# A change to a kernel

A Trainium2 kernel in raw Bass. Each change is traced through the code before it is run; then its result is given, and at the end why.

## The inputs

From the reference program:

~~~python
D_MODEL = 1024
BATCH = 1
SEQ = 256
DEPTH = 1
MEM_LEN = 256
BLOCK = 128
WINDOW = 128
EPS = 1e-6
DA_HEADS = 8
DA_HEAD_DIM = 64
DA_V_DIM = 2 * DA_HEAD_DIM
WA_HEADS = 16
WA_KV_HEADS = 4
WA_HEAD_DIM = 64
XA_HEADS = 4
XA_HEAD_DIM = 256
N_BRANCH = 3
DA_QK_W = DA_HEADS * 2 * DA_HEAD_DIM
DA_V_W = DA_HEADS * DA_V_DIM
WA_Q_W = WA_HEADS * WA_HEAD_DIM
WA_KV_W = WA_KV_HEADS * WA_HEAD_DIM
XA_W = XA_HEADS * XA_HEAD_DIM
GATE_W = N_BRANCH * D_MODEL
IN_WIDTHS = (DA_QK_W, DA_QK_W, DA_V_W, WA_Q_W, WA_KV_W, WA_KV_W, XA_W, GATE_W)
IN_W = sum(IN_WIDTHS)
N_EXPERTS = 16
EC_FACTOR = 2
D_EXPERT = 2048
LAMBDA_STD = 0.1
DEPTH_2 = 2
N_MIXERS = 2
HEAD_DIM = 64
N_HEADS = D_MODEL // HEAD_DIM
MIX_WIDTH = N_HEADS * HEAD_DIM
N_KV_A = max(1, N_HEADS // 8)
N_KV_B = max(1, N_HEADS // 4)
MOBA_BLOCK = 256
MOBA_TOPK = 3
MOBA_Q_CHUNK = 16
ROPE_THETA = 10000.0
NORM_EPS = 1e-5
NEG = -1e30
N_LAYERS_A = (DEPTH_2 + 1) // 2
N_LAYERS_B = DEPTH_2 // 2
DEPTH_3 = 2
D_FF = 2816
def setup_inputs(seed=0):
    out = dict(first_inputs(seed))
    for name, value in second_inputs(seed + 1).items():
        if name != "x":
            out[name + "_2"] = value
    for name, value in third_inputs(seed + 2).items():
        if name != "x":
            out[name + "_3"] = value
    return out
def setup_inputs(seed=0):
    import zlib
    import numpy as np
    out = dict(_drawn_inputs(seed))
    spreads = {}
    factors = {'mem_norm_g': 2.672, 'da_lambda_k2': 4.067}
    for name, (base, spread) in spreads.items():
        noise = np.random.default_rng([zlib.crc32(name.encode()), seed]).standard_normal(out[name].shape)
        drawn = base * np.exp(spread * noise) if base else spread * noise
        out[name] = __import__('jax').numpy.asarray(drawn.astype(out[name].dtype))
    for name, factor in factors.items():
        out[name] = (out[name] * factor).astype(out[name].dtype)
    return out
~~~

## The kernel

This version passes the check below. Parts that the changes do not touch are left out, as marked.

~~~python
from contextlib import ExitStack
import numpy as np
import concourse.bass as bass
from concourse import mybir
F32 = mybir.dt.float32
FR = mybir.dt.float32r
ALU = mybir.AluOpType
ACT = mybir.ActivationFunctionType
AX = mybir.AxisListType
P = 128
T = 256
D = 1024
# ... lines 13 to 15 left out
SLOT_UNIT = {0: 32, 1: 34, 2: 36, 3: 38, 4: 0, 5: 2, 6: 4, 7: 6, 8: 8, 9: 10, 10: 28, 11: 30}
# ... lines 17 to 25 left out
def const_tables():
# ... lines 27 to 49 left out
    tt = p % 64
# ... lines 51 to 60 left out
    out["reset"] = np.tile((np.arange(T) % 64 != 0) * 1.0, (P, 1))
    sel = np.zeros((P, 8, 16))
    selt = np.zeros((P, 8, P))
# ... lines 64 to 82 left out
class Queue:
    def __init__(self, sem):
        self.sem = sem
# ... lines 86 to 88 left out
    def wait(self, toks):
        for t in toks:
# ... lines 91 to 95 left out
            key, sem, v = t
            if self.seen.get(key, 0) < v:
                self.seen[key] = v
                self.ops.append(lambda e, sem=sem, v=v: e.wait_ge(sem, v))
    def do(self, fn, *toks, inc=True):
        self.wait(toks)
        if not inc:
            self.ops.append(fn)
            return None
        self.n += 1
        self.ops.append(lambda e, fn=fn: fn(e).then_inc(self.sem, 1))
        return (id(self), self.sem, self.n)
    def now(self):
        return (id(self), self.sem, self.n) if self.n else None
# ... lines 110 to 112 left out
def MM(o, l, r, start, stop, skip=False):
    return lambda e: e.matmul(o, l, r, start=start, stop=stop, skip_group_check=skip)
def TR(o, i, ident):
    return lambda e: e.transpose(o, i, ident)
def TT(o, a, b, op):
    return lambda e: e.tensor_tensor(o, a, b, op)
def TS(o, a, s1, s2, op0, op1=None):
    if op1 is None:
        return lambda e: e.tensor_scalar(o, a, s1, None, op0)
    return lambda e: e.tensor_scalar(o, a, s1, s2, op0, op1)
def STT(o, a, s, b, op0, op1):
    return lambda e: e.scalar_tensor_tensor(out=o, in0=a, scalar=s, in1=b, op0=op0, op1=op1)
def CP(o, i):
    return lambda e: e.tensor_copy(o, i)
def RCP(o, i):
    return lambda e: e.reciprocal(o, i)
# ... lines 129 to 132 left out
def AC(o, i, f, **kw):
    return lambda e: e.activation(o, i, f, **kw)
def build(nc, A, out):
    with ExitStack() as ctx:
        def sb(name, cols):
            return ctx.enter_context(nc.sbuf_tensor(name, [P, cols], F32))
        def sem(name):
            return ctx.enter_context(nc.semaphore(name))
        af, ar = [], []
        for i in range(len(PARTS) - 1):
            n = (PARTS[i + 1] - PARTS[i]) * U
            with nc.sbuf_tensor("af%d" % i, [P, n], F32) as a:
                pass
            af.append(a)
            ar.append(ctx.enter_context(nc.sbuf_tensor("ar%d" % i, [P, n], FR)))
# ... lines 148 to 154 stand in the diff
        queues, n_out = emit(nc, A, out, mem, sems, ld_sem, plan, [])
        PE, DV, AT, PO, SP = queues
        blk = ctx.enter_context(nc.Block())
        @blk.sync
        def _(e):
            SP.play(e)
            e.wait_ge(sems["s_out"], n_out)
        @blk.tensor
        def _(e):
            PE.play(e)
        @blk.scalar
        def _(e):
            AT.play(e)
        @blk.vector
        def _(e):
            DV.play(e)
        @blk.gpsimd
        def _(e):
            PO.play(e)
def emit(nc, A, out, mem, sems, ld_sem, plan, seen_loads):
    if True:
# ... lines 176 to 182 stand in the diff
        def V(name, i=0):
            o = VEC[name][0] + i
            return vec[:, o:o + 1]
        def Vs(name, i, n):
            o = VEC[name][0] + i
            return vec[:, o:o + n]
# ... lines 189 to 198 left out
        def B(i, n=1):
            return unit_f(12 + 2 * i, 2 * n)
        def R(i, n=1):
            return unit_r(12 + 2 * i, 2 * n)
        WH = [unit_r(0, 2), unit_r(4, 2)]
        WL = [unit_r(2, 2), unit_r(6, 2)]
        XP = (unit_r(8, 2), unit_r(10, 2))
        def f_(ap):
            return ap.bitcast(F32)
        def F(ap, n=8):
            return ap.rearrange("p (f t) -> p f t", f=n)
        IDN = C("ident")
        bank_rel = [[] for _ in range(8)]
        class Banks:
            def __init__(self, ids):
                self.ids, self.i = ids, 0
            def get(self):
                b = self.ids[self.i % len(self.ids)]
                self.i += 1
                w = bank_rel[b]
                bank_rel[b] = []
                return b, w
        def free_bank(b, *toks):
            bank_rel[b] = list(toks)
# ... lines 223 to 229 left out
        def fill(parts):
# ... lines 231 to 234 left out
            base = unit_f(SLOT_UNIT[s], 2)
            for view, src in parts:
                def go(e, dst=view(base), src=src, q=ld_sem[s]):
                    e.dma_start(dst, src).then_inc(q, 16)
                SP.ops.append(go)
                ld_n[s] += 16
            return s, base, ("ld%d" % s, ld_sem[s], ld_n[s])
        def load(*parts):
            seen_loads.append(None)
            rq[0] += 1
            return fill(parts)
        def free_slot(s, *toks):
            slot_rel[s] = list(toks)
        def issue(i, n, parts):
            s, base, tl = fill(parts)
# ... lines 250 to 253 left out
            for h in range(2):
                c = h * step
                hi, lo, src = WH[j][:, c:c + step], WL[j][:, c:c + step], base[:, c:c + step]
# ... lines 257 to 274 left out
        def bar():
            return [q.now() for q in (PE, DV, AT, PO) if q.now()]
        def small(dst, src, g=0):
            def go(e, dst=dst, src=src, q=sems[("s_small", "s_small2")[g]]):
                e.dma_start(dst, src).then_inc(q, 16)
            AT.ops.append(go)
            ldc[g] += 16
        def first_x(e):
            e.dma_start(B(0), A["xT"]).then_inc(sems["s_small"], 16)
# ... lines 284 to 287 left out
        CONST = ("const", sems["s_small"], ldc[0])
# ... lines 289 to 296 left out
        CONST2 = ("const2", sems["s_small2"], ldc[1])
# ... lines 298 to 301 left out
        SM2 = sm[:, 768:1024]
        DB = Banks([0, 1])
        KB = Banks([0, 1, 2, 3, 4, 5, 6, 7])
# ... lines 305 to 319 left out
        def split(src, pair, k, *toks):
            hi, lo = (F(v, v.shape[1] // T)[:, k, :] for v in pair)
            a = AT.do(AC(hi, src, ACT.Copy), *toks)
            return [a, DV.do(TT(lo, src, f_(hi), ALU.subtract), a)]
        def staged(n, first, second, lag=2):
            a, r = [], []
            for f in range(n + lag):
                if f < n:
                    a.append(first(f))
                if f >= lag:
                    r.append(second(f - lag, a[f - lag]))
            return r
        def rms(src, tmp, dst, eps, g, banks, *toks, pair=None, pair_w=()):
            t = rstd_of(src, tmp, eps, banks, [list(toks)] * 4)
            pe = PE.now()
            def first(f):
                o = F(dst)[:, f, :]
                d = DV.do(STT(o, F(src)[:, f, :], g(f), RSTD, ALU.mult, ALU.mult), t, pe)
                return d if pair is None else (d, AT.do(AC(F(pair[0])[:, f, :], o, ACT.Copy), d, list(pair_w)))
            def second(f, d):
                if pair is None:
                    return [d]
                d, a = d
                hi, lo = (F(v)[:, f, :] for v in pair)
                return [a, DV.do(TT(lo, F(dst)[:, f, :], f_(hi), ALU.subtract), d, a)]
            return staged(8, first, second)
        def ln(y, tmp, dst, eps, g, b_, banks, ready, pair):
            b, w = banks.get()
            t = fmsum(F(y), 8, b, w, [ready[f // 2] for f in range(8)])
            mu = ps[:, b, 0:T].unsqueeze(1).broadcast_to((P, 2, T))
            r = []
            for j in range(4):
                v = F(y)[:, 2 * j:2 * j + 2, :]
                r.append(DV.do(TT(v, v, mu, ALU.subtract), t))
            free_bank(b, r[-1])
            t0 = r[-1]
            t = rstd_of(y, tmp, eps, banks, r)
            pe = PE.now()
# ... lines 358 to 370 stand in the diff
        def MM3(o, left, right, start, stop, *toks, inc=False, skip=False):
            (lh, ll), (rh, rl) = left, right
            PE.do(MM(o, lh, rh, start, False, skip), *toks, inc=False)
            PE.do(MM(o, lh, rl, False, False, skip), inc=False)
            return PE.do(MM(o, ll, rh, False, stop, skip), inc=inc)
        def both(pair, fn):
            return fn(pair[0]), fn(pair[1])
        def rdy(ready, k):
            return ready[k] if isinstance(ready, tuple) else ready
        def fm(x, wl, evac, ready, banks):
            wp, ends, jb = wl
            wp = both(wp, k_)
# ... lines 383 to 393 left out
        def run(g):
            last = None
            for last in g:
                pass
            return last
        def k_(ap, k=8):
            return ap.rearrange("p (k n) -> p k n", k=k)
        def wk(src, c0, n=256):
            return (lambda s: k_(s[:, 0:8 * n]), src.rearrange("(k p) n -> p k n", p=P)[:, :, c0:c0 + n])
        def proj_fm(x, src, c0, ncols, evac, ready, banks):
            for c in range(0, ncols, 256):
                yield from fm(x, split_load(2048, wk(src, c0 + c)), lambda bk, t, c=c: evac(c // 256, bk, t), ready, banks)
        def proj_tm(x, src, c0, ncols, evac, ready, banks):
            for c in range(0, ncols, 256):
                n = min(256, ncols - c)
                wp, ends, j = split_load(8 * n, wk(src, c0 + c, n))
                v = both(wp, k_)
                b, w = banks.get()
                for h in range(2):
                    for tt in range(2):
                        for k in range(4 * h, 4 * h + 4):
                            t = MM3(ps[:, b, tt * n:(tt + 1) * n], both(x, lambda u: u[:, k, tt * P:(tt + 1) * P]),
                                    both(v, lambda u: u[:, k, :]), k == 0 and tt == 0, k == 7, w, rdy(ready, k), ends[h],
                                    inc=(tt == 1 and k % 4 == 3), skip=True)
                    wfree[j][h] = [t]
                    if h == 1:
                        free_bank(b, *evac(c, ps[:, b, 0:2 * n].rearrange("p (t n) -> p t n", t=2), t))
                    yield t
# ... lines 422 to 450 left out
        def cp_act(dst, scale=None):
            def f(j, bk, t):
                n = bk.shape[1]
                kw = {} if scale is None else {"scale": scale}
                return [AT.do(AC(dst[:, 2 * j:2 * j + n, :], bk, ACT.Copy, **kw), t)]
            return f
        def cp_tm(dst):
            def f(c, bk, t):
                return [AT.do(AC(dst[:, :, c:c + bk.shape[2]], bk, ACT.Copy), t)]
            return f
        def to_tm(src, dst, banks, *toks):
            r = []
            first = True
# ... lines 464 to 591 left out
        def par(a, b, ra=1, rb=1):
            live, at = {0: a, 1: b}, [0, 0]
            while live:
                i = min(live, key=lambda i: (at[i] + 1) / (ra, rb)[i])
                at[i] += 1
                try:
                    next(live[i])
                except StopIteration:
                    del live[i]
# ... lines 601 to 619 left out
        H = both(XP, F)
        pr = lambda i, j: (R(i), R(j))
# ... lines 622 to 626 left out
        xtm = lambda b: b.rearrange("p (t n) -> p t n", t=2)
# ... lines 628 to 630 left out
        def first():
            yield from proj_fm(H, W1, 0, 1024, cp_act(F(daq), 0.125), t_h, DB)
# ... lines 633 to 676 left out
        def dense_a():
            yield from proj_fm(both(mp, F), WK, 0, 1024, cp_act(F(mk)), tm2, DB)
            yield from proj_tm(both(mp, F), WK, 1024, 1024, cp_tm(xtm(xaq)), tm2, DB)
            AT.wait([PE.now()])
# ... lines 681 to 708 left out
        def oda_split(j, bk, t):
            hi, lo = (F(v)[:, 2 * j:2 * j + 2, :] for v in op)
# ... lines 711 to 719 left out
        def branch(o, wname, ready, G, add):
            def ev(j, bk, t):
                g, dst = (F(v)[:, 2 * j:2 * j + 2, :] for v in (G, merged))
# ... lines 723 to 728 left out
        def dense_b():
            yield from gate(0, B(2))
            yield from branch(both(op, F), "w_da_o", tod, B(2), False)
            AT.wait([DV.now()])
# ... lines 733 to 774 left out
        def resid(j, bk, t, scale=None):
            d = X[:, 2 * j:2 * j + 2, :]
            if scale is None:
                return [DV.do(TT(d, bk, d, ALU.add), t)]
            return [DV.do(STT(d, d, scale, bk, ALU.mult, ALU.add), t)]
        run(proj_fm(both(mgp, F), A["w_out"], 0, 1024, resid, tmg, KB))
        t1 = bar()
        def finish(src):
            SP.wait(bar())
            def go(e, src=src):
                e.dma_start(out, src).then_inc(out_sem, 16)
            SP.ops.append(go)
        def fin():
            return (PE, DV, AT, PO, SP), 16
# ... lines 789 to 802 stand in the diff
            slots.append(i)
            free_slot(i, *tx4)
        h2 = B(1)
        th = rms(x, B(9), h2, 1e-6, lambda f: V("ffn_norm_g", f), KB, t1)
        H2T = xtm(B(2))
        s, base, tl = load((lambda q: q[:, 0:128].rearrange("p (k n) -> p k n", k=8),
                            A["w_router"].rearrange("(k p) n -> p k n", p=P)))
        wr = base[:, 0:128].rearrange("p (k n) -> p k n", k=8)
        b, w = KB.get()
        for tt in range(2):
            for k in range(8):
                t = PE.do(MM(ps[:, b, tt * 16:tt * 16 + 16], F(h2)[:, k, tt * P:(tt + 1) * P], wr[:, k, :], k == 0, k == 7),
# ... lines 815 to 833 left out
        for tt in range(2):
# ... lines 835 to 850 left out
        for tt in range(2):
# ... lines 852 to 891 left out
        for g in range(4):
            for q in range(4):
                ba, wa_ = EB.get()
                bu, wu = EB.get()
                for k in range(8):
                    for n, bb in (("w_exp_gate", ba), ("w_exp_up", bu)):
                        s, base, tl = load((lambda s: k_(s, 4),
                                            A[n][4 * g:4 * g + 4, k * P:(k + 1) * P, q * 512:(q + 1) * 512].rearrange("e p n -> p e n")))
                        for e in range(4):
                            c = (4 * g + e) * 32
                            t = PE.do(MM(ps[32 * e:32 * e + 32, bb, :], XE[:, k, c:c + 32], k_(base, 4)[:, e, :], k == 0, k == 7),
                                      tl, txe, wa_, wu, inc=e == 3)
                        free_slot(s, t)
                S1 = tw[:, (q % 2) * 512:(q % 2 + 1) * 512]
# ... lines 906 to 918 left out
            for k in range(16):
                for c in range(2):
                    s, base, tl = load((lambda s: k_(s, 4),
# ... lines 922 to 950 left out
        for l in range(2):
# ... lines 952 to 958 left out
            def rope(dst, j, ready, *toks):
# ... lines 960 to 965 left out
                ta = DV.do(TT(tmp, ps[:, b, :].rearrange("p (i t) -> p i t", t=T), sn, ALU.mult), t)
# ... lines 967 to 1001 left out
            tb = bar()
# ... lines 1003 to 1020 left out
        side(xw[:, 0:sum(CT[n] for n in LATE)], A["consts2"], bar())
        TMP, Y = B(1), B(2)
        FB, QB = Banks([0, 1, 2, 3]), Banks([4, 5, 6, 7])
        ALPHA = float((2 * 2) ** 0.25)
        ytok = [None] * 4
        def ynew(scale):
            def f(j, bk, t):
# ... lines 1028 to 1036 stand in the diff
            ap_ = (unit_r(18, 6)[:, 0:22 * T], unit_r(24, 6)[:, 0:22 * T])
            act = both(ap_, lambda v: F(v, 22))
            tfree = [[] for _ in range(4)]
            tst = bar()
            ta = []
            for c in range(11):
                G = tw[:, (c % 4) * 512:(c % 4 + 1) * 512].rearrange("p (i t) -> p i t", t=T)
                tk = []
                def ev0(bk, t):
                    tk.append(AT.do(AC(G, bk, ACT.Silu), t, tfree[c % 4]))
                    return tk
                def ev1(bk, t):
                    d = DV.do(TT(G, G, bk, ALU.mult), t, tk)
                    hi, lo = (v[:, 2 * c:2 * c + 2, :] for v in act)
                    a = AT.do(AC(hi, G, ACT.Copy), d, tst)
                    tfree[c % 4] = [a, DV.do(TT(lo, G, f_(hi), ALU.subtract), a)]
                    ta.extend([tfree[c % 4]] * 2)
                    return [d]
                for i, ev in enumerate((ev0, ev1)):
                    run(fm(H, split_load(2048, wk(src, i * 2816 + c * 256)), ev, ready, FB))
            run(acc_fm(act, 22, A["ffn_w_out_3"][l, idx], ynew(2 * ALPHA), tuple(ta), QB))
        def sgu(ready):
            ready = tuple(ready)
            tb = bar()
            VB, UB = B(5, 2), B(3, 2)
            U_, Vt = F(UB, 16), VB.rearrange("p (t n) -> p t n", t=2)
# ... lines 1063 to 1068 stand in the diff
                AT.do(AC(d, d, ACT.Gelu), t)
                return [t]
# ... lines 1071 to 1124 stand in the diff
        if STOP == 5:
            finish(x)
            return fin()
        sgu(tx)
        tx = norm3(0, 1, 1e-5)
        if STOP == 6:
            finish(x)
            return fin()
# ... lines 1133 to 1139 stand in the diff
        def rwkv():
            t0 = bar()
            S0, S1, S2_, S3 = (unit_f(u, 2) for u in (0, 2, 4, 6))
            DT = cst[:, NFIRST:NFIRST + BIG]
            XX = B(1)
            R_, K_, SG, A_, G_, VV = B(3), B(4), B(5), B(6), B(7), B(8)
# ... lines 1146 to 1165 stand in the diff
                    t = PE.do(MM(ps[0:n, b, 0:T], wv[:, k, :], xm[:, k, :], k == 0, k == 7),
                              *((w, t, tl) if k == 0 else ()), inc=k == 7)
# ... lines 1168 to 1178 stand in the diff
            s2, b2, tl2 = load((lambda q: q[0:64, 0:1024], A["rwkv_w2_3"]), (lambda q: q[0:64, 1024:2048], A["rwkv_a2_3"]))
            s4, b4, tl4 = load((lambda q: q[:, 0:1024], A["rwkv_g2_3"][0:P, :]), (lambda q: q[0:32, 1024:2048], A["rwkv_g2_3"][P:160, :]))
            fence()
            k8 = lambda v: v.rearrange("p (k n) -> p k n", k=8)
            z1, z2 = tw[0:64, 0:T], tw[0:64, T:2 * T]
            z3, z4 = tw[:, 2 * T:3 * T], tw[0:32, 3 * T:4 * T]
            def second(parts, j):
                b, w = FB.get()
                for i in range(2):
                    f = 2 * j + i
                    for n, (wv, z, t) in enumerate(parts):
# ... lines 1190 to 1246 stand in the diff
                    t = PE.do(MM(ps[:, b, tt * 16:tt * 16 + 16], F(S0)[:, f, tt * P:(tt + 1) * P], sel[:, f, :], f == 0, f == 7),
                              w, t, inc=f == 7)
            BON = RSTD[:, 0:32]
# ... lines 1250 to 1257 stand in the diff
            e_ = AT.do(AC(S1, S1, ACT.Exp, scale=cd), t)
# ... lines 1259 to 1265 stand in the diff
            AT_m, BT_m, KT_m = xtm(S0), xtm(S1), xtm(S2_)
            ttm = to_tm(F(KK), AT_m, QB, tall) + to_tm(F(BV), BT_m, QB, tall) + to_tm(F(K_), KT_m, QB, tall)
            def v4(m):
                return m.rearrange("p (t h i s) -> p t h i s", t=2, h=2, i=8)
            def pairs(left, right, mask, dst, banks):
                for tt in range(2):
                    for par_ in range(2):
                        b, w = banks.get()
                        for i in range(8):
                            for cp in range(2):
                                c0 = tt * P + cp * 64
                                rows = slice(64 * par_, 64 * par_ + 64)
                                t = PE.do(MM(ps[64 * cp:64 * cp + 64, b, i * 64:(i + 1) * 64], F(left)[rows, i, c0:c0 + 64],
                                             F(right)[rows, i, c0:c0 + 64], True, True),
                                          w, tall, inc=(i == 7 and cp == 1))
                        o = v4(dst)[:, tt, par_, :, :]
                        t = DV.do(TT(o, ps[:, b, :].rearrange("p (i s) -> p i s", i=8),
                                     C(mask).unsqueeze(1).broadcast_to((P, 8, 64)), ALU.mult), t, pairs_w)
                        free_bank(b, t)
                return t
            pairs_w = bar()
# ... lines 1287 to 1296 stand in the diff
            NM = tw
            t = DV.do(TT(m3(T_), m3(N_), bc("ml0"), ALU.mult), tp, ttm)
            t2 = DV.do(TT(m3(G), m3(NT), bc("mu0"), ALU.mult), tp, ttm)
# ... lines 1300 to 1305 stand in the diff
                    for h in range(2):
                        b, w = banks.get()
                        for i in range(8):
                            for cp in range(2):
                                rows = slice(64 * cp, 64 * cp + 64)
                                t = PE.do(MM(ps[rows, b, i * 64:(i + 1) * 64], left(tt, h, i)[rows, :], right(tt, h, i)[rows, :], True, True),
                                          w, *toks, q(tt, h) if q else [], inc=(i == 7 and cp == 1))
                        t = fn(tt, h, ps[:, b, :].rearrange("p (i s) -> p i s", i=8), t)
                        free_bank(b, t)
                        r.append(t)
                return r
            def at4(m):
                return lambda tt, h, i: v4(m)[:, tt, h, i, :]
            def vat(m):
# ... lines 1320 to 1326 stand in the diff
                nmdone = PE.now()
                if lev < 5:
                    tn = DV.do(TT(m3(NM[:, :]), m3(NT), bc("mu%d" % (lev + 1)), ALU.mult), nmdone)
                def add_to(m, *toks):
                    def f(tt, h, bk, t):
                        o = v4(m)[:, tt, h, :, :]
                        return DV.do(TT(o, o, bk, ALU.add), t, *toks)
                    return f
                if lev < 5:
# ... lines 1336 to 1343 stand in the diff
            for c in range(4):
                tt, cp = c // 2, c % 2
                b, w = QB.get()
                rows = slice(64 * cp, 64 * cp + 64)
                for i in range(8):
                    for h in range(2):
                        t = PE.do(MM(ps[64 * h:64 * h + 64, b, i * 64:(i + 1) * 64], vat(AT_m)(tt, h, i)[rows, :], at4(G)(tt, h, i)[rows, :], True, True),
                                  w, tG[2 * tt], tG[2 * tt + 1], inc=(i == 7 and h == 1))
                t = AT.do(AC(W1[:, :, c, :], ps[:, b, :].rearrange("p (i t) -> p i t", i=8), ACT.Copy), t, tinv)
                free_bank(b, t)
                tw1.append(t)
            Vm = xtm(VV)
# ... lines 1356 to 1364 left out
            SQ, YN, VB = Z, B(4), B(6)
# ... lines 1366 to 1395 left out
            for c in range(4):
                tt, cp = c // 2, c % 2
                rows = slice(64 * cp, 64 * cp + 64)
                tu, ty = [], []
# ... lines 1400 to 1425 left out
                for h in range(2):
                    w = bank_rel[4 + h]
                    for i in range(8):
                        t = PE.do(MM(ps[rows, 4 + h, i * 64:(i + 1) * 64], at4(RBT)(tt, h, i)[rows, :], Us[rows, h, i, :], True, True),
                                  w, tu, inc=i == 7)
# ... lines 1431 to 1442 left out
            def gated(j, bk, t):
                t = DV.do(TT(F(R_)[:, 2 * j:2 * j + 2, :], bk, F(G_)[:, 2 * j:2 * j + 2, :], ALU.mult), t)
                q = split(F(R_)[:, 2 * j:2 * j + 2, :], XP, slice(2 * j, 2 * j + 2), t)
                r.extend([q, q])
                return [t]
            tw0 = bar()
            wfree[0], wfree[1] = [tw0, tw0], [tw0, tw0]
            to_fm(xtm(YN), gated, QB, tgn_done)
            run(proj_fm(H, A["rwkv_w_o_3"], 0, 1024, ynew(ALPHA), tuple(r), FB))
        rwkv()
        tx = norm3(1, 1, 1e-5)
        if STOP == 8:
# ... lines 1455 to 1461 stand in the diff
def kernel(**inputs):
    import concourse.bacc as _bacc
    from concourse.bass_utils import run_bass_kernel_spmd as _run
    I = {n: np.asarray(a) for n, a in inputs.items()}
    nc = _bacc.Bacc("TRN2", target_bir_lowering=False, num_devices=1)
    arrays, A = {}, {}
    def give(name, a):
        a = np.ascontiguousarray(a)
        arrays["in_" + name] = a
        A[name] = nc.dram_tensor("in_" + name, a.shape, mybir.dt.from_np(a.dtype), kind="ExternalInput").ap()
# ... lines 1472 to 1497 left out
~~~

## The check

Each version is built for the chip and then run in the instruction-level simulator with its race detector on. The run must end, and the outputs must be finite and agree with the reference within bounds. A version can fail by a data race, a semaphore race, a deadlock, NaN or inf, wrong values, a read of memory that it has not written, or a refusal by the build. The simulator fills memory that was never written with NaN and refuses most reads of bytes that still belong to an earlier tile.

## Change 1, to the kernel above

~~~diff
--- before.py
+++ after.py
@@ -148,7 +148,7 @@
         mem = dict(af=af, ar=ar, cst=sb("cst", NCONST), vec=sb("vec", NVEC), xw=sb("xw", 3 * 1024),
                    ptw=sb("ptw", 1024), tw=sb("tw", 4 * 512), sm=sb("sm", 1024),
                    ps=ctx.enter_context(nc.psum_tensor("ps", [P, 8, 512], F32)))
-        sems = {n: sem(n) for n in ("s_pe", "s_dve", "s_act", "s_pool", "s_sp", "s_small", "s_small2", "s_out", "s_side")}
+        sems = {n: sem(n) for n in ("s_pe", "s_dve", "s_act", "s_pool", "s_sp", "s_small", "s_small2", "s_out", "s_side", "s_side2")}
         ld_sem = [sem("s_ld%d" % i) for i in range(NSLOT)]
         plan = []
         emit(nc, A, out, mem, sems, ld_sem, None, plan)
@@ -176,7 +176,7 @@
         af, ar, cst, vec, xw, ptw, tw, sm, ps = (mem[n] for n in ("af", "ar", "cst", "vec", "xw", "ptw", "tw", "sm", "ps"))
         PE, DV, AT, PO, SP = (Queue(sems[n]) for n in ("s_pe", "s_dve", "s_act", "s_pool", "s_sp"))
         ld_n = [0] * NSLOT
-        out_sem, side_sem = sems["s_out"], sems["s_side"]
+        out_sem, side_sem = sems["s_out"], (sems["s_side"], sems["s_side2"])
         ldc = [0, 0]
         def C(name):
             return (xw if name in LATE else cst)[:, COFF[name]:COFF[name] + CT[name]]
@@ -358,13 +358,15 @@
             def first(f):
                 s, o = F(tmp)[:, f, :], F(dst)[:, f, :]
                 a = DV.do(STT(s, F(y)[:, f, :], g(f), RSTD, ALU.mult, ALU.mult), t, pe)
-                h = AT.do(AC(F(pair[0])[:, f, :], s, ACT.Identity, bias=b_(f)), a)
+                h = AT.do(AC(F(pair[0])[:, f, :], s, ACT.Identity, bias=b_(f)), a) if pair else None
                 if f % 2:
                     c = DV.do(TS(o, s, b_(f), None, ALU.add), a, t0)
                 else:
                     c = AT.do(AC(o, s, ACT.Identity, bias=b_(f)), a, t0)
                 return c, h
             def second(f, ch):
+                if pair is None:
+                    return [ch[0]]
                 hi, lo = (F(v)[:, f, :] for v in pair)
                 return [*ch, DV.do(TT(lo, F(dst)[:, f, :], f_(hi), ALU.subtract), *ch)]
             return staged(8, first, second)
@@ -789,14 +791,14 @@
         if STOP == 1:
             finish(x)
             return fin()
-        sd = [0]
-        def side(dst, src, *toks):
+        sd = [0, 0]
+        def side(dst, src, *toks, g=0):
             PO.wait(toks)
             def go(e, dst=dst, src=src):
-                e.dma_start(dst, src).then_inc(side_sem, 16)
+                e.dma_start(dst, src).then_inc(side_sem[g], 16)
             PO.ops.append(go)
-            sd[0] += 16
-            return ("side", side_sem, sd[0])
+            sd[g] += 16
+            return ("side%d" % g, side_sem[g], sd[g])
         fence()
         tx4 = bar()
         for i in range(4, 11):
@@ -1028,9 +1030,9 @@
                 ytok[j] = DV.do(STT(F(Y)[:, 2 * j:2 * j + 2, :], X[:, 2 * j:2 * j + 2, :], scale, bk, ALU.mult, ALU.add), t)
                 return [ytok[j]]
             return f
-        def norm3(l, i, eps):
+        def norm3(l, i, eps, pair=XP):
             return ln(Y, TMP, x, eps, lambda f: V("ln_g_3", (3 * l + i) * 8 + f), lambda f: V("ln_b_3", (3 * l + i) * 8 + f),
-                      FB, list(ytok), XP)
+                      FB, list(ytok), pair)
         def ffn(l, idx, ready):
             ready = tuple(ready)
             src = A["ffn_w_in_3"][l, idx]
@@ -1063,6 +1065,11 @@
             side(B(7), A["b_in_v"].partition_broadcast(P), tb)
             side(B(8), A["sgu_ln_g_3"].partition_broadcast(P))
             ts_ = side(B(9), A["sgu_ln_b_3"].partition_broadcast(P))
+            side(B(1), A["spT"], g=1)
+            tl = side(B(2), A["b_sp"].partition_broadcast(P), g=1)
+            sp, bs = (B(i).rearrange("p (g t) -> p g t", g=16) for i in (1, 2))
+            tm = PO.do(lambda e: e.affine_select(out=sp, in_=sp, compare_op=ALU.is_ge, fill=0.0, base=0,
+                                                 pattern=[[0, 16], [1, P]], channel_multiplier=-1), tl)
             def ev_v(c, bk, t):
                 d = Vt[:, :, c:c + 256]
                 t = DV.do(TT(d, bk, B(7)[:, c:c + 256].unsqueeze(1).broadcast_to((P, 2, 256)), ALU.add), t, ts_)
@@ -1071,54 +1078,61 @@
             def ev_u(j, bk, t):
                 for i in range(2):
                     r = AT.do(AC(U_[:, 2 * j + i, :], bk[:, i, :], ACT.Gelu, bias=V("sgu_b_in_3", 2 * j + i)), t)
+                utok.append(r)
                 return [r]
             run(proj_tm(H, A["sgu_w_in_3"], 2048, 2048, ev_v, ready, FB))
             tv = bar()
             stt = SM2[:, 0:48].rearrange("p (t c s) -> p t c s", t=2, c=4)
             mvv = SM2[:, 48:52].rearrange("p (t c) -> p t c", t=2)
-            for tt in range(2):
-                for c in range(4):
-                    t = DV.do(lambda e, o=stt[:, tt, c, :], i=Vt[:, tt, c * 512:(c + 1) * 512]: e.bn_stats(o, i), tv)
-                t = DV.do(lambda e, o=mvv[:, tt, :], i=stt[:, tt, :, :]: e.bn_aggr(o, i), t)
             rs = SM2[:, 52:54]
-            t = DV.do(TS(rs, mvv[:, :, 1], 1e-5, None, ALU.add), t)
-            t = AT.do(AC(rs, rs, ACT.Sqrt), t)
-            t = DV.do(RCP(rs, rs), t)
-            for tt in range(2):
-                d = Vt[:, tt, :]
-                a = DV.do(TS(d, d, mvv[:, tt, 0:1], rs[:, tt:tt + 1], ALU.subtract, ALU.mult), t)
-                a = DV.do(TT(d, d, B(8), ALU.mult), a)
-                tv = DV.do(TT(d, d, B(9), ALU.add), a)
-            run(proj_fm(H, A["sgu_w_in_3"], 0, 2048, ev_u, ready, FB))
-            s, base, tl = load((lambda q: q, A["spT"]))
-            sb_, base2, tl2 = load((lambda q: q, A["b_sp"].partition_broadcast(P)))
-            sp = base.rearrange("p (g t) -> p g t", g=16)
-            bs = base2.rearrange("p (g t) -> p g t", g=16)
+            vdone = []
+            def v_norm():
+                t = tv
+                for tt in range(2):
+                    for c in range(4):
+                        t = DV.do(lambda e, o=stt[:, tt, c, :], i=Vt[:, tt, c * 512:(c + 1) * 512]: e.bn_stats(o, i), tv)
+                    t = DV.do(lambda e, o=mvv[:, tt, :], i=stt[:, tt, :, :]: e.bn_aggr(o, i), t)
+                    yield
+                t = DV.do(TS(rs, mvv[:, :, 1], 1e-5, None, ALU.add), t)
+                t = AT.do(AC(rs, rs, ACT.Sqrt), t)
+                yield
+                t = DV.do(RCP(rs, rs), t)
+                for tt in range(2):
+                    for c in range(2):
+                        q = slice(c * 1024, c * 1024 + 1024)
+                        d = Vt[:, tt, q]
+                        a = DV.do(TS(d, d, mvv[:, tt, 0:1], rs[:, tt:tt + 1], ALU.subtract, ALU.mult), t)
+                        a = DV.do(TT(d, d, B(8)[:, q], ALU.mult), a)
+                        vdone.append(DV.do(TT(d, d, B(9)[:, q], ALU.add), a))
+                        yield
             uh, ul = F(R(7, 2), 16), F(R(3, 2), 16)
-            tm = PO.do(lambda e: e.affine_select(out=sp, in_=sp, compare_op=ALU.is_ge, fill=0.0, base=0,
-                                                 pattern=[[0, 16], [1, P]], channel_multiplier=-1), tl)
-            tu = bar()
             fr = [[], []]
             r = []
-            for j in range(8):
+            utok = []
+            def spatial(j):
                 b, w = FB.get()
                 for i in range(2):
                     for c in range(2):
                         g = 2 * j + i
                         t = PE.do(MM(ps[:, b, i * T + c * P:i * T + (c + 1) * P], Vt[:, c, g * P:(g + 1) * P], sp[:, g, :], True, True),
-                                  *((w, tv, tm) if i + c == 0 else ()), inc=i + c == 2)
+                                  *((w, vdone, tm) if i + c == 0 else ()), inc=i + c == 2)
                 tmp = tw[:, (j % 2) * 512:(j % 2 + 1) * 512].rearrange("p (i c t) -> p i c t", i=2, c=2)
                 t = DV.do(TT(tmp, ps[:, b, :].rearrange("p (i c t) -> p i c t", i=2, c=2),
-                             bs[:, 2 * j:2 * j + 2, :].unsqueeze(2).broadcast_to((P, 2, 2, P)), ALU.add), t, tl2, fr[j % 2])
+                             bs[:, 2 * j:2 * j + 2, :].unsqueeze(2).broadcast_to((P, 2, 2, P)), ALU.add), t, tl, fr[j % 2])
                 free_bank(b, t)
-                u = U_[:, 2 * j:2 * j + 2, :]
                 g_ = tmp.rearrange("p i c t -> p i (c t)")
-                t = DV.do(TT(g_, u, g_, ALU.mult), t, tu)
-                a = AT.do(AC(uh[:, 2 * j:2 * j + 2, :], g_, ACT.Copy), t)
+                t = DV.do(TT(g_, U_[:, 2 * j:2 * j + 2, :], g_, ALU.mult), t, utok[j])
+                a = AT.do(AC(uh[:, 2 * j:2 * j + 2, :], g_, ACT.Copy), t, vdone)
                 fr[j % 2] = [a, DV.do(TT(ul[:, 2 * j:2 * j + 2, :], g_, f_(uh[:, 2 * j:2 * j + 2, :]), ALU.subtract), a)]
-                r += [fr[j % 2]] * 2
-            free_slot(s, *bar())
-            free_slot(sb_, *bar())
+                r.extend([fr[j % 2]] * 2)
+            def dense_u():
+                n = 0
+                for _ in proj_fm(H, A["sgu_w_in_3"], 0, 2048, ev_u, ready, FB):
+                    n += 1
+                    if n > 8:
+                        spatial(n - 9)
+                    yield
+            par(dense_u(), v_norm(), 17, 16)
             run(acc_fm((uh, ul), 16, A["sgu_w_out_3"], ynew(ALPHA), tuple(r), QB))
         ffn(0, 0, tx)
         tx = norm3(0, 0, 4e-5)
@@ -1133,7 +1147,7 @@
         ffn(0, 1, tx)
         tx = norm3(0, 2, 4e-5)
         ffn(1, 0, tx)
-        norm3(1, 0, 4e-5)
+        norm3(1, 0, 4e-5, None)
         if STOP == 7:
             finish(x)
             return fin()
@@ -1146,20 +1160,19 @@
             ta = DV.do(TT(F(XX)[:, :, 1:T], X[:, :, 0:T - 1], X[:, :, 1:T], ALU.subtract), t0)
             tb = DV.do(TS(F(XX)[:, :, 0:1], X[:, :, 0:1], -1.0, None, ALU.mult), t0)
             txx = [ta, tb]
-            nxm = [0]
-            xm_free = [list(t0), list(t0)]
-            def mixed(m, two=True):
-                i = nxm[0] % 2
-                nxm[0] += 1
-                d = (B(2), B(9))[i]
-                r = []
-                pe = PE.now()
-                for f in range(8):
+            PA, PB = pr(5, 6), pr(7, 9)
+            S3m = B(4)
+            def mixed(m, d, w, pair=None):
+                def first(f):
                     t = DV.do(STT(F(d)[:, f, :], F(XX)[:, f, :], V("rwkv_mu_3", 8 * m + f), X[:, f, :], ALU.mult, ALU.add),
-                              txx, xm_free[i])
-                    r.append(split(F(d)[:, f, :], XP, f, t, pe) if two else t)
-                xm_free[i] = list(r[-1]) if two else []
-                return (i, F(d), t) if not two else tuple(r)
+                              txx, w)
+                    return (t, AT.do(AC(F(pair[0])[:, f, :], F(d)[:, f, :], ACT.Copy), t, w)) if pair else t
+                def second(f, t):
+                    if not pair:
+                        return t
+                    hi, lo = (F(v)[:, f, :] for v in pair)
+                    return [t[1], DV.do(TT(lo, F(d)[:, f, :], f_(hi), ALU.subtract), *t)]
+                return tuple(staged(8, first, second))
             def lora(xm, t, wv, tl, n, func, dst):
                 b, w = FB.get()
                 for k in range(8):
@@ -1168,11 +1181,18 @@
                 q = AT.do(AC(dst, ps[0:n, b, 0:T], func), t)
                 free_bank(b, q)
                 return t, q
-            run(proj_tm(H, A["rwkv_w_rkv_3"][2], 0, 1024, cp_tm(xtm(VV)), mixed(2), FB))
-            run(proj_fm(H, A["rwkv_w_rkv_3"][0], 0, 1024, cp_act(F(R_)), mixed(0), FB))
-            run(proj_fm(H, A["rwkv_w_rkv_3"][1], 0, 1024, cp_act(F(K_)), mixed(1), FB))
+            m2 = mixed(2, B(2), t0, XP)
+            gv = proj_tm(H, A["rwkv_w_rkv_3"][2], 0, 1024, cp_tm(xtm(VV)), m2, FB)
+            next(gv)
+            m0 = mixed(0, S3m, t0, PA)
+            run(gv)
+            pv_done = bar()
+            gr = proj_fm(both(PA, F), A["rwkv_w_rkv_3"][0], 0, 1024, cp_act(F(R_)), m0, FB)
+            next(gr)
+            m1 = mixed(1, B(2), pv_done, PB)
+            run(gr)
+            run(proj_fm(both(PB, F), A["rwkv_w_rkv_3"][1], 0, 1024, cp_act(F(K_)), m1, FB))
             tdn = bar()
-            xm_free = [tdn, tdn]
             kv_ = lambda n: A[n].rearrange("(k p) n -> p k n", p=P)
             s1, b1, tl1 = load((lambda q: k_(q[:, 0:512]), kv_("rwkv_w1_3")), (lambda q: k_(q[:, 512:1024]), kv_("rwkv_a1_3")))
             s3, b3_, tl3 = load((lambda q: k_(q[:, 0:1280]), kv_("rwkv_g1_3")))
@@ -1190,57 +1210,65 @@
                         t = PE.do(MM(ps[:, b, i * T:(i + 1) * T], wv[:, f * P:(f + 1) * P], z, n == 0, n == len(parts) - 1),
                                   w, t, tl2, tl4, inc=n == len(parts) - 1)
                 return b, t
-            for m, wv, z, func, w2, bias, dst in ((3, b1[:, 0:512], z1, ACT.Tanh, b2[0:64, 0:1024], "rwkv_w0_3", SG),
-                                                  (4, b1[:, 512:1024], z2, ACT.Copy, b2[0:64, 1024:2048], "rwkv_a0_3", A_)):
-                i, xm, t = mixed(m, False)
-                tp, t = lora(xm, t, k8(wv), tl1, 64, func, z)
-                xm_free[i] = [tp]
+            tside = [("side0", side_sem[0], sd[0])]
+            KK, BV = B(2), B(9)
+            sel = C("sel").rearrange("p (f h) -> p f h", f=8)
+            selt = C("selt").rearrange("p (f m) -> p f m", f=8)
+            def first_of(m, d, w, wv, z, func):
+                xm = mixed(m, d, w)
+                return lora(F(d), list(xm), k8(wv), tl1, 64, func, z)
+            def second_of(w2, z, t, bias, dst):
                 for j in range(4):
                     b, t2 = second([(w2, z, t)], j)
                     for i in range(2):
                         r = AT.do(AC(F(dst)[:, 2 * j + i, :], ps[:, b, i * T:(i + 1) * T], ACT.Sigmoid, bias=V(bias, 2 * j + i)), t2)
                     free_bank(b, r)
-            i, xm, t = mixed(5, False)
+                return r
+            p3, t3_ = first_of(3, S0, tdn, b1[:, 0:512], z1, ACT.Tanh)
+            p4, t4_ = first_of(4, S3, tdn, b1[:, 512:1024], z2, ACT.Copy)
+            tsg = second_of(b2[0:64, 0:1024], z1, t3_, "rwkv_w0_3", SG)
+            tas = second_of(b2[0:64, 1024:2048], z2, t4_, "rwkv_a0_3", A_)
+            for f in range(8):
+                t = DV.do(TS(F(KK)[:, f, :], F(K_)[:, f, :], V("rwkv_k_k_3", f), None, ALU.mult), tdn)
+            t = AT.do(AC(BV, KK, ACT.Square), t, tdn)
+            xm5 = list(mixed(5, S0, [p3]))
+            b, w = FB.get()
+            for f in range(8):
+                t = PE.do(MM(ps[0:16, b, 0:T], sel[:, f, :], F(BV)[:, f, :], f == 0, f == 7), w, t, tside, inc=f == 7)
+            tsq = t
+            n16 = SM2[0:16, 0:T]
+            t = AT.do(AC(n16, ps[0:16, b, 0:T], ACT.Sqrt), t)
+            free_bank(b, t)
+            t = DV.do(TS(n16, n16, 1e-12, None, ALU.max), t)
+            tn16 = DV.do(RCP(n16, n16), t)
+            for f in range(8):
+                t2 = DV.do(lambda e, o=F(S1)[:, f, :], i=F(SG)[:, f, :]: e.tensor_tensor_scan(o, C("reset"), i, 0.0, ALU.mult, ALU.add),
+                           tsg, tdn, tside)
             g1 = k8(b3_[:, 0:1280])
-            tp, ta = lora(xm, t, g1[:, :, 0:P], tl3, P, ACT.Sigmoid, z3)
-            tp, tb = lora(xm, t, g1[:, :, P:160], tl3, 32, ACT.Sigmoid, z4)
+            tp, ta = lora(F(S0), xm5, g1[:, :, 0:P], tl3, P, ACT.Sigmoid, z3)
+            tp, tb = lora(F(S0), xm5, g1[:, :, P:160], tl3, 32, ACT.Sigmoid, z4)
+            tk = []
             for j in range(4):
-                b, t2 = second([(b4[:, 0:1024], z3, ta), (b4[0:32, 1024:2048], z4, tb)], j)
-                r = AT.do(AC(F(G_)[:, 2 * j:2 * j + 2, :], ps[:, b, :].rearrange("p (i t) -> p i t", t=T), ACT.Copy), t2)
+                b, w = FB.get()
+                for i in range(2):
+                    t = PE.do(MM(ps[:, b, i * T:(i + 1) * T], selt[0:16, 2 * j + i, :], n16, True, True), w, tn16, inc=i == 1)
+                d = F(KK)[:, 2 * j:2 * j + 2, :]
+                t = DV.do(TT(d, d, ps[:, b, :].rearrange("p (i t) -> p i t", t=T), ALU.mult), t)
+                free_bank(b, t)
+                tk.append(t)
+            for j in range(4):
+                b, t = second([(b4[:, 0:1024], z3, ta), (b4[0:32, 1024:2048], z4, tb)], j)
+                r = AT.do(AC(F(G_)[:, 2 * j:2 * j + 2, :], ps[:, b, :].rearrange("p (i t) -> p i t", t=T), ACT.Copy), t)
                 free_bank(b, r)
             free_slot(s1, PE.now())
             for s_ in (s2, s3, s4):
                 free_slot(s_, PE.now())
-            tc = bar() + [("side", side_sem, sd[0])]
-            KK, BV = B(2), B(9)
-            for f in range(8):
-                t = DV.do(TS(F(KK)[:, f, :], F(K_)[:, f, :], V("rwkv_k_k_3", f), None, ALU.mult), tc)
-            t = AT.do(AC(BV, KK, ACT.Square), t, tc)
-            sel = C("sel").rearrange("p (f h) -> p f h", f=8)
-            selt = C("selt").rearrange("p (f m) -> p f m", f=8)
-            b, w = FB.get()
-            for f in range(8):
-                t = PE.do(MM(ps[0:16, b, 0:T], sel[:, f, :], F(BV)[:, f, :], f == 0, f == 7), w, t, tc, inc=f == 7)
-            n16 = SM2[0:16, 0:T]
-            t = AT.do(AC(n16, ps[0:16, b, 0:T], ACT.Sqrt), t)
-            free_bank(b, t)
-            t = DV.do(TS(n16, n16, 1e-12, None, ALU.max), t)
-            t = DV.do(RCP(n16, n16), t)
-            tk = []
-            for j in range(4):
-                b, w = FB.get()
-                for i in range(2):
-                    t2 = PE.do(MM(ps[:, b, i * T:(i + 1) * T], selt[0:16, 2 * j + i, :], n16, True, True), w, t, inc=i == 1)
-                d = F(KK)[:, 2 * j:2 * j + 2, :]
-                t2 = DV.do(TT(d, d, ps[:, b, :].rearrange("p (i t) -> p i t", t=T), ALU.mult), t2)
-                free_bank(b, t2)
-                tk.append(t2)
-            t = DV.do(TT(BV, KK, A_, ALU.mult), tk, PE.now())
+            t = DV.do(TT(BV, KK, A_, ALU.mult), tk, tsq, tas)
             for f in range(8):
                 t = DV.do(TS(F(A_)[:, f, :], F(A_)[:, f, :], -1.0, V("rwkv_k_a_3", f), ALU.add, ALU.mult), t)
             tK = DV.do(STT(K_, A_, 1.0, K_, ALU.add, ALU.mult), t)
             for f in range(8):
-                t = DV.do(STT(F(S0)[:, f, :], F(R_)[:, f, :], V("rwkv_r_k_3", f), F(K_)[:, f, :], ALU.mult, ALU.mult), tK)
+                t = DV.do(STT(F(S0)[:, f, :], F(R_)[:, f, :], V("rwkv_r_k_3", f), F(K_)[:, f, :], ALU.mult, ALU.mult), tK, tp)
             b, w = FB.get()
             for tt in range(2):
                 for f in range(8):
@@ -1250,8 +1278,6 @@
             BON_t = DV.do(CP(BON, ps[:, b, 0:32]), t)
             free_bank(b, BON_t)
             cd = -float(np.exp(-0.5))
-            for f in range(8):
-                t2 = DV.do(lambda e, o=F(S1)[:, f, :], i=F(SG)[:, f, :]: e.tensor_tensor_scan(o, C("reset"), i, 0.0, ALU.mult, ALU.add), tK)
             t = DV.do(TT(SG, S1, SG, ALU.subtract), t2)
             c = AT.do(AC(S2_, S1, ACT.Exp, scale=-cd), t2)
             a = AT.do(AC(SG, SG, ACT.Exp, scale=cd), t)
@@ -1259,7 +1285,7 @@
             t2 = DV.do(TT(BV, BV, S2_, ALU.mult), c)
             t3 = DV.do(TT(K_, K_, S2_, ALU.mult), c, tK)
             t1 = DV.do(STT(KK, KK, -1.0, SG, ALU.mult, ALU.mult), a)
-            t4 = DV.do(TT(R_, R_, S1, ALU.mult), e_, PE.now())
+            t4 = DV.do(TT(R_, R_, S1, ALU.mult), e_)
             PC = RSTD[:, 32:64].rearrange("p (f c) -> p f c", f=8)
             t5 = DV.do(CP(PC, S1.rearrange("p (f c t) -> p f c t", f=8, c=4)[:, :, :, 63]), e_)
             tall = [t1, t2, t3, t4, t5]
@@ -1287,10 +1313,9 @@
             N_, NT, A2T, RBT, RKT = S3, DT, B(1), B(5), B(6)
             pairs(KK, BV, "low", N_, FB)
             pairs(BV, KK, "upp", NT, FB)
-            pairs(K_, KK, "upp", A2T, FB)
-            pairs(BV, R_, "uppi", RBT, FB)
-            pairs(K_, R_, "uppi", RKT, FB)
-            tp = bar()
+            pairs(K_, KK, "upp", A2T, KB)
+            pairs(K_, R_, "uppi", RKT, KB)
+            tp = PE.now()
             T_, G, XS = B(2), B(4), B(9)
             bc = lambda n: C(n).unsqueeze(1).broadcast_to((P, 32, 64))
             m3 = lambda v: v.rearrange("p (a s) -> p a s", s=64)
@@ -1300,6 +1325,8 @@
             tn = DV.do(TT(m3(NM[:, :]), m3(NT), bc("mu1"), ALU.mult), tp)
             tT = [DV.do(TT(m3(T_), m3(T_), bc("eye64"), ALU.add), t)] * 4
             tG = [DV.do(TT(m3(G), m3(G), bc("eye64"), ALU.add), t2)] * 4
+            pairs(BV, R_, "uppi", RBT, KB)
+            gread = PE.now()
             def blk(left, right, banks, fn, *toks, q=None):
                 r = []
                 for tt in range(2):
@@ -1320,7 +1347,6 @@
                 return lambda tt, h, i: m[:, tt, (2 * i + h) * 64:(2 * i + h) * 64 + 64]
             def of(*lists):
                 return lambda tt, h: [v[2 * tt + h] for v in lists]
-            gread = []
             for lev in range(1, 6):
                 tX = blk(at4(NM), at4(T_), KB,
                          lambda tt, h, bk, t: AT.do(AC(v4(XS)[:, tt, h, :, :], bk, ACT.Copy), t, gread), tn, q=of(tT))
@@ -1336,8 +1362,8 @@
                     tT = blk(at4(G), at4(XS), KB, add_to(T_, nmdone), q=of(tG, tX))
                 tG = blk(at4(XS), at4(G), KB, add_to(G), q=of(tG, tX))
                 gread = PE.now()
-            tgn = side(tw[:, 0:1024], A["rwkv_gn_g_3"].partition_broadcast(P), nmdone)
-            tgn = side(tw[:, 1024:2048], A["rwkv_gn_b_3"].partition_broadcast(P))
+            tgn = side(tw[:, 0:1024], A["rwkv_gn_g_3"].partition_broadcast(P), nmdone, g=1)
+            tgn = side(tw[:, 1024:2048], A["rwkv_gn_b_3"].partition_broadcast(P), g=1)
             tinv = [nmdone]
             W1 = S3.rearrange("p (i c t) -> p i c t", i=8, c=4)
             tw1 = []
@@ -1455,7 +1481,7 @@
             finish(x)
             return fin()
         ffn(1, 1, tx)
-        norm3(1, 2, 4e-5)
+        norm3(1, 2, 4e-5, None)
         finish(x)
         return fin()
 _VEC_SRC = list(VEC)
~~~

### Trace

1. Hunks in order.
- `sems` gains `s_side2`; `side_sem` becomes a pair.
- `ln`: with `pair` None there is no hi copy and `second` returns `[ch[0]]`.
- `side(..., g=0)` counts per semaphore, with keys `side0` and `side1`.
- `norm3` gains `pair`.
- `sgu`: `spT` and `b_sp` go to B(1), B(2) by `side` g=1; `affine_select` moves up; `v_norm`, `spatial`, `dense_u` run under `par(..., 17, 16)`.
- `mixed` takes a destination, a wait and a pair; PA = R(5),R(6); PB = R(7),R(9); `S3m` = B(4).
- LoRA, kk norm and scan are reordered over S0, S1, S3, B(2), B(9).
- `t4` loses a PE wait; `pairs` uses KB; `tp` becomes `PE.now()`; the RBT pairs move after the T_/G set-up; `tgn` uses g=1; two `norm3` calls pass None.

2. `ln` with None. `first` writes `s`, then `o` on DV or AT behind `a, t0`; `second` returns before unpacking `pair`. The None callers are followed by `bar()` in `rwkv` and in `finish`. Nothing reads XP before `mixed(2, ..., XP)` writes it. Closed.

3. Semaphores. Could a wait on `ts_` be met by another DMA's increments? B(7), B(8), B(9) raise side0; the next two raise side1, so 32 on side1 means both `spT` and `b_sp` landed. The `ts_` value is the total of all side0 DMAs issued. The Trainium skill's DMA page warns that DMAs sharing a semaphore can fill each other's count; waiting for the full total avoids that. The `tgn` DMAs reach 48 and 64 on side1, and Pool has already waited for 32 in `affine_select`. Whether omitted lines name `side_sem` directly cannot be seen.

4. `sgu` memory. B(i) starts at unit 12+2i, so B(1) = 14-15, B(2) = 16-17, U_ = 18-21, Vt = 22-25, B(7) = 26-27, B(8) = 28-29. A unit pair is 2048 columns, as in the removed slots. TMP is B(1) and Y is B(2): do the new DMAs race with the norm's reads? The first `side` waits `tb = bar()`, and the later Pool DMAs follow it. At the end `ynew` writes B(2), while DV reads `bs` there. Those writes wait on matmuls gated by `tuple(r)`, whose DV tokens come after every `bs` read. TMP is overwritten only after those results, so PE is finished with `sp`. Closed.

5. `par` by hand. Keys are (at+1)/17 and (at+1)/16, so the sides alternate a1, b1, a2, b2. `v_norm` yields 2 + 1 + 4 = 7 times; its four `vdone` tokens exist by b7, b8 stops, then a9 calls `spatial(0)`. So `vdone` holds four tokens there. If `fm` yields twice per chunk as `proj_tm` does, a9 is the first half of chunk 4 and `utok[0..3]` exist; a12 calls `spatial(3)`; a16 calls `spatial(7)` with chunk 7 evacuated. The body of `fm` is left out; the 9-offset and the 17 fit sixteen yields.

6. `spatial` aliases. uh = units 26-29 covers B(7), B(8): the AT write waits `vdone`, after the last B(8) read and after the B(7) reads. ul = units 18-21 is U_: slice 2j is overwritten only after `a`, which waits on the multiply that read it. Other `ev_u` calls write other slices. `tmp` in `tw` alternates behind `fr[j % 2]`. Banks: chunk 4 holds one FB bank, `spatial(0)` and `spatial(1)` take the next two, chunk 5 the fourth; with one bank per chunk, chunk 4's bank has its evacuation token before its turn returns. Each spatial matmul is start and stop alone, so clearing bits in its bank loses no sum.

7. Normalisation chain: statistics wait `tv`, `bn_aggr` waits the last `bn_stats`, and `TS`, `Sqrt`, `RCP` each wait the previous token. Each 1024-column piece then chains TS, TT, TT through `a`. Closed.

8. Projections in `rwkv`. m2 writes B(2) and XP behind `t0`, which includes PE's last read of XP. m0 writes B(4) and R(5), R(6) behind `t0`. m1 rewrites B(2) behind `pv_done`, a bar emitted after V and m0. K's evacuation writes B(4): was m0's lo subtract finished reading it? R's matmuls waited for m0, and PE reaches K's later. SG, A_, G_ overwrite PA and PB only behind later PE tokens.

9. LoRA and kk. S0 and S3 are former weight buffers, written behind `tdn`, a bar; `fence()` precedes their use. m5 rewrites S0 behind `p3`, the matmul that read m3. The later S0 product waits `tp`, the second gate LoRA. Square writes B(9); its PE sum is `tsq`, which the new BV write waits along with `tk` and `tas`. `sel` and `reset` wait `tside`. The scan's `t2` is not rebound before `TT(SG, S1, SG...)`; the `t2` in `second_of` is local.

10. Moving the scan ahead removes order that `c` carried, because `c` waits the earlier scan. Does `t3`, which writes K_, race with the S0 products reading K_? Those products feed the head sums: the first matmul waits the last product, and DV's `CP(BON, ...)` waits that PE result. Every later DV op starts behind that wait. R_ closes the same way, and PE never read R_ there, so the dropped `PE.now()` ordered nothing needed.

11. Riskiest: `tp = PE.now()` replaces `bar()`, yet `TT(m3(T_), m3(N_), ...)` reads DV results. The Trainium skill's VectorE page says a same-engine read-after-write needs a semaphore, so program order is not enough. Trace the banks: N_ takes four FB banks, each released by its DV token. NT takes the same four and waits all of those, so N_ is done. The A2T pairs take four KB banks and RKT the next four; eight consecutive gets visit all eight banks, including 0-3, which carry NT's tokens. Matmuls complete in program order, so the last RKT matmul proves all NT and N_ writes finished. It also proves PE's reads of KK (now T_) and K_ (now G) are done; `ttm` covers the transposes.

12. The RBT pairs now follow T_ and G, and read BV = B(9) and R_ = B(3). XS is B(9): its first AT write waits `gread = PE.now()`, taken after those pairs. RBT lands in B(5), whose SG readers are inside `pairs_w`. The later reads of A2T, RKT and RBT come after the `blk` calls, which cycle KB through all eight banks and wait each release. NM in `tw` waits `tp`, past the reads of z1..z4.

13. Weighing: no unordered access, uninitialised read or illegal operand was found; tokens come from earlier emitted work, so no cycle appears. The riskiest access is the DV read of NT after `tp`, closed by `pairs(K_, KK, "upp", A2T, KB)` and `pairs(K_, R_, "uppi", RKT, KB)` taking every bank. What remains uncertain is the yield count of `fm` and any hidden use of the old semaphore. The forecast is a pass.

Verdict before the run: it passes the check (chance of passing: 85 in 100).

### Result

The version passed the check.

## Why change 1 passed

A near version failed with a semaphore race:

~~~text
SemaphoreRace: DVE (I-24767) waits for semaphore $108 s_side >= 64, which can be met by Pool (I-26576) (incremented it to 16), Pool (I-26580) (incremented it to 32), Pool (I-26581) (incremented it to 48), Pool (I-26582) (incremented it to 64) and also by Pool (I-26581) (incremented it to 48), Pool (I-26582) (incremented it to 64), Pool (I-26583) (incremented it to 80), Pool (I-26584) (incremented it to 96): on hardware the wait may pass after either.
~~~

From that version to this one (the hunks that bear on the fault; 2 others are left out):

~~~diff
--- before.py
+++ after.py
@@ -149,5 +149,5 @@
                    ptw=sb("ptw", 1024), tw=sb("tw", 4 * 512), sm=sb("sm", 1024),
                    ps=ctx.enter_context(nc.psum_tensor("ps", [P, 8, 512], F32)))
-        sems = {n: sem(n) for n in ("s_pe", "s_dve", "s_act", "s_pool", "s_sp", "s_small", "s_small2", "s_out", "s_side")}
+        sems = {n: sem(n) for n in ("s_pe", "s_dve", "s_act", "s_pool", "s_sp", "s_small", "s_small2", "s_out", "s_side", "s_side2")}
         ld_sem = [sem("s_ld%d" % i) for i in range(NSLOT)]
         plan = []
@@ -177,5 +177,5 @@
         PE, DV, AT, PO, SP = (Queue(sems[n]) for n in ("s_pe", "s_dve", "s_act", "s_pool", "s_sp"))
         ld_n = [0] * NSLOT
-        out_sem, side_sem = sems["s_out"], sems["s_side"]
+        out_sem, side_sem = sems["s_out"], (sems["s_side"], sems["s_side2"])
         ldc = [0, 0]
         def C(name):
@@ -792,12 +792,12 @@
             finish(x)
             return fin()
-        sd = [0]
-        def side(dst, src, *toks):
+        sd = [0, 0]
+        def side(dst, src, *toks, g=0):
             PO.wait(toks)
             def go(e, dst=dst, src=src):
-                e.dma_start(dst, src).then_inc(side_sem, 16)
+                e.dma_start(dst, src).then_inc(side_sem[g], 16)
             PO.ops.append(go)
-            sd[0] += 16
-            return ("side", side_sem, sd[0])
+            sd[g] += 16
+            return ("side%d" % g, side_sem[g], sd[g])
         fence()
         tx4 = bar()
@@ -1066,6 +1066,6 @@
             side(B(8), A["sgu_ln_g_3"].partition_broadcast(P))
             ts_ = side(B(9), A["sgu_ln_b_3"].partition_broadcast(P))
-            side(B(1), A["spT"])
-            tl = side(B(2), A["b_sp"].partition_broadcast(P))
+            side(B(1), A["spT"], g=1)
+            tl = side(B(2), A["b_sp"].partition_broadcast(P), g=1)
             sp, bs = (B(i).rearrange("p (g t) -> p g t", g=16) for i in (1, 2))
             tm = PO.do(lambda e: e.affine_select(out=sp, in_=sp, compare_op=ALU.is_ge, fill=0.0, base=0,
~~~

The easiest place to break was the wait on `ts_` in `ev_v`. DVE needs B(7), and later B(8) and B(9), while two further Pool DMAs, `spT` and `b_sp`, are already in flight.

On side0 the printed calls are `consts2` (16) and the B(7), B(8), B(9) loads (32, 48, 64). So `ts_` is 64, the full total, and no later increment can stand in. The line that keeps this is `side(B(1), A["spT"], g=1)` with its neighbour, backed by `then_inc(side_sem[g], 16)` and the separate count `sd[g]`.

In the near version all six DMAs raised `s_side`, to 96. The message says the wait for 64 can be met by Pool I-26576, I-26580, I-26581, I-26582, or by I-26581 to I-26584. The last two are likely `spT` and `b_sp`, and DVE could then read a bias not yet landed.

The message states the rule. The Trainium skill's DMA page agrees: two DMAs in flight on one semaphore can fill each other's count. Harm on a chip is likely by that page, but not run.

On side1, `tl` waits for 32. The `tgn` DMAs come later, after Pool's own wait on `tl` and behind `nmdone`, so they cannot fill that count.

The trace in hindsight. Step 3 decided it: `spT` and `b_sp` raise side1, and `ts_` is the side0 total. The message's 64 and 96 agree with that count. 

Recounted and right: `par` with `spatial(0)` at the ninth trip and `spatial(7)` at the sixteenth, seven yields of `v_norm`, units 26-29 for `uh` and 18-21 for `ul`, and eight KB gets covering all banks before `tp`.

Steps 5 and 6 rested on the left-out body of `fm`; step 3 left open a hidden use of `side_sem`. The run shows no build failure from such a use, and no wrong order from the yield count, in the simulator only.

To carry over. When a change issues more DMAs on a semaphore whose earlier total is still to be waited for, check whether the new increments can fill that count; a separate semaphore and count for the new group, each waited at its full total, closes it.
